# A change to a kernel

A Trainium2 kernel in Tile for eight cores. Each change is traced through the code before it is run; then its result is given, and at the end why.

## The inputs

From the reference program:

~~~python
D_MODEL = 1024
BATCH = 1
SEQ = 1024
DEPTH = 1
CHUNK = 64
N_META = 16
Q_BLOCK = 128
SB_HEADS = 8
SB_HEAD_DIM = 64
SB_WIDTH = SB_HEADS * SB_HEAD_DIM
SB_SCALE = SB_HEAD_DIM ** -0.5
HG_HEADS = 4
HG_KEY_DIM = 128
HG_VAL_DIM = 128
HG_KEY_WIDTH = HG_HEADS * HG_KEY_DIM
HG_VAL_WIDTH = HG_HEADS * HG_VAL_DIM
HG_SCALE = HG_KEY_DIM ** -0.5
N_BRANCH = 2
SPLIT_SIZES = (SB_WIDTH, SB_WIDTH, SB_WIDTH, SB_WIDTH,
               HG_KEY_WIDTH, HG_KEY_WIDTH, HG_VAL_WIDTH, HG_VAL_WIDTH,
               D_MODEL, D_MODEL)
IN_COLS = sum(SPLIT_SIZES)
EPS = 1e-6
kernel_name = "hybrid_stickbreak_hgrn2_block"
_drawn_inputs = setup_float32
def setup_float32(seed: int = 0) -> dict:
    key = jax.random.key(0)
    ks = jax.random.split(key, 10)
    f32 = jnp.float32
    x = jax.random.normal(ks[0], (BATCH, SEQ, D_MODEL), f32)
    meta = jax.random.normal(ks[1], (N_META, D_MODEL), f32)
    norm_g = 1.0 + 0.02 * jax.random.normal(ks[2], (DEPTH, D_MODEL), f32)
    w_in = jax.random.normal(ks[3], (DEPTH, D_MODEL, IN_COLS), f32) * D_MODEL ** -0.5
    w_sb_out = jax.random.normal(ks[4], (DEPTH, SB_WIDTH, D_MODEL), f32) * SB_WIDTH ** -0.5
    w_hg_out = jax.random.normal(ks[5], (DEPTH, HG_VAL_WIDTH, D_MODEL), f32) * HG_VAL_WIDTH ** -0.5
    w_out = jax.random.normal(ks[6], (DEPTH, D_MODEL, D_MODEL), f32) * D_MODEL ** -0.5
    hg_norm_g = 1.0 + 0.02 * jax.random.normal(ks[7], (DEPTH, HG_VAL_WIDTH), f32)
    hg_lb_logits = 0.1 * jax.random.normal(ks[8], (DEPTH + 1, HG_KEY_WIDTH), f32)
    final_norm_g = 1.0 + 0.02 * jax.random.normal(ks[9], (D_MODEL,), f32)
    return {"x": x, "meta": meta, "norm_g": norm_g, "w_in": w_in, "w_sb_out": w_sb_out,
            "w_hg_out": w_hg_out, "w_out": w_out, "hg_norm_g": hg_norm_g,
            "hg_lb_logits": hg_lb_logits, "final_norm_g": final_norm_g}
def setup_float32(seed=0):
    import zlib
    import numpy as np
    out = dict(_drawn_inputs(seed))
    spreads = {}
    factors = {'meta': 4.542,
     'norm_g': 5.076,
     'hg_norm_g': 8.0,
     'hg_lb_logits': 8.0,
     'final_norm_g': 2.851}
    for name, (base, spread) in spreads.items():
        noise = np.random.default_rng([zlib.crc32(name.encode()), seed]).standard_normal(out[name].shape)
        drawn = base * np.exp(spread * noise) if base else spread * noise
        out[name] = __import__('jax').numpy.asarray(drawn.astype(out[name].dtype))
    for name, factor in factors.items():
        out[name] = (out[name] * factor).astype(out[name].dtype)
    return out
def setup_inputs():
    return {k: jnp.asarray(v).astype(jnp.bfloat16) for k, v in setup_float32(0).items()}
~~~

## The kernel

This version passes the check below.

~~~python
from contextlib import ExitStack
import ml_dtypes
import numpy as np
import concourse.bass as bass
import concourse.tile as tile
from concourse import mybir
from concourse.replica_groups import get_cc_xor_peer_info
F32 = mybir.dt.float32
BF = mybir.dt.bfloat16
I32 = mybir.dt.int32
AF = mybir.ActivationFunctionType
OP = mybir.AluOpType
GROUPS = [list(range(8))]
EPS = 1e-6
NEG = -30000.0
LEVELS = (1, 2, 4, 8, 16)
def input_shard_spec():
    return {
        "hg_norm_g": (None, ("core_a", "core_b")),
        "hg_lb_logits": (None, ("core_a", "core_b")),
    }
def _const_block():
    p = np.arange(128)[:, None]
    c = np.arange(128)[None, :]
    ident = (p == c).astype(np.float32)
    negtri = -(p > c).astype(np.float32)
    negones = -np.ones((128, 128), np.float32)
    maskneg = np.where(p >= c, NEG, 0.0).astype(np.float32)
    q = p % 32
    t = np.arange(32)[None, :]
    ms = [(q == t)]
    for B in LEVELS:
        ms.append((q // (2 * B) == t // (2 * B)) & (q % (2 * B) < B) & (t % (2 * B) >= B))
    return np.concatenate([ident, -ident, negtri, negones, maskneg] + [m.astype(np.float32) for m in ms], axis=1)
def kernel(tc: tile.TileContext, ins: dict, outs: list) -> None:
    nc = tc.nc
    x, meta, w_in = ins["x"], ins["meta"], ins["w_in"]
    out = outs[0]
    consts_d = nc.inline_tensor(_const_block().astype(ml_dtypes.bfloat16), name="cblk")
    fl_np = np.zeros((8, 2), np.float32)
    fl_np[0::2, 0] = 1.0
    fl_np[1::2, 1] = 1.0
    flags_d = nc.inline_tensor(fl_np, name="cflags")
    with ExitStack() as es:
        es.enter_context(tc.manual_schedule(engines={mybir.EngineType.SP, mybir.EngineType.Activation, mybir.EngineType.PE, mybir.EngineType.DVE, mybir.EngineType.Pool}))
        pid = nc.sync.partition_id()
        hg, half = pid // 2, pid % 2
        pid_v = nc.vector.partition_id()
        half_v = pid_v % 2
        cp = es.enter_context(tc.sbuf_pool(name="cp", bufs=1))
        wp = es.enter_context(tc.sbuf_pool(name="wp", bufs=1))
        big = es.enter_context(tc.sbuf_pool(name="big", bufs=1))
        xp = es.enter_context(tc.sbuf_pool(name="xp", bufs=3))
        sm = es.enter_context(tc.sbuf_pool(name="sm", bufs=4))
        wk = es.enter_context(tc.sbuf_pool(name="wk", bufs=3))
        pp = es.enter_context(tc.psum_pool(name="pp", bufs=1))
        def mm_tile(name):
            return pp.tile([128, 512], F32, name=name, tag="mm", bufs=4)
        uAB = big.tile([128, 16, 512], BF, name="uAB", tag="u16")
        uA, uB = uAB[:, 0:8, :], uAB[:, 8:16, :]
        pair = es.enter_context(ExitStack())
        srecv = big.tile([128, 8, 128], BF, name="srecv")
        cx = pair.enter_context(tc.collective(replica_groups=GROUPS, shared_outs=[uB, srecv[:]], sems=2))
        xsem, ssem = cx.sems
        cst = cp.tile([128, 640 + 192], BF, name="cst")
        ident = cst[:, 0:128]
        negident = cst[:, 128:256]
        negtri = cst[:, 256:384]
        negones = cst[:, 384:512]
        maskneg = cst[:, 512:640]
        gT = cp.tile([128, 8], BF, name="gT")
        def load_cols(dst, start, n):
            nc.sync.dma_start(out=dst, in_=w_in[0, :, bass.ds(start, n)].rearrange("(k p) c -> p k c", p=128))
        xt = [None] * 9
        def load_x(i):
            t = xp.tile([128, 1024], BF, name="xt", tag="xt", bufs=10)
            if i == 4:
                nc.sync.dma_start(out=t[0:16, :], in_=meta[:, :])
            else:
                nc.sync.dma_start(out=t[:], in_=x[0, bass.ds(half * 512 + 128 * i, 128), :])
            xt[i] = t
        wf = wp.tile([128, 8, 128], BF, name="wf", tag="wf")
        wq = wp.tile([128, 8, 128], BF, name="wq", tag="wq")
        wig = wp.tile([128, 8, 256], BF, name="wig", tag="wig")
        wqk = wp.tile([128, 8, 128], BF, name="wqk", tag="wqk")
        wgv = wp.tile([128, 8, 128], BF, name="wgv", tag="wgv")
        load_x(0)
        load_x(1)
        load_x(4)
        nc.scalar.dma_start(out=cst[:], in_=consts_d[:, :])
        nc.scalar.dma_start(out=gT[:], in_=ins["norm_g"][0, :].rearrange("(k p) -> p k", p=128))
        pid_a = nc.scalar.partition_id()
        half_a = pid_a % 2
        load_x(2)
        load_x(3)
        load_cols(wq[:], hg * 128 + 2048, 128)
        lbl = cp.tile([128, 2], BF, name="lbl")
        nc.sync.dma_start(out=lbl[:], in_=ins["hg_lb_logits"].rearrange("a k -> k a"))
        gv = cp.tile([128, 128], BF, name="gv")
        nc.sync.dma_start(out=gv[:], in_=ins["hg_norm_g"][0:1, :].broadcast_to([128, 128]))
        load_cols(wf[:], hg * 128 + 2560, 128)
        load_cols(wig[:, :, 0:128], hg * 128 + 3072, 128)
        load_cols(wig[:, :, 128:256], hg * 128 + 3584, 128)
        load_cols(wqk[:, :, 0:64], pid * 64, 64)
        load_cols(wqk[:, :, 64:128], pid * 64 + 512, 64)
        load_cols(wgv[:, :, 0:64], pid * 64 + 1536, 64)
        load_cols(wgv[:, :, 64:128], pid * 64 + 1024, 64)
        flg = cp.tile([128, 2], F32, name="flg")
        nc.sync.dma_start(out=flg[:], in_=flags_d[bass.ds(pid, 1), :].broadcast_to([128, 2]))
        wgs = []
        def load_gate(k):
            nc.sync.dma_start(out=wgs[k][:], in_=w_in[0, :, 4096 + 512 * k:4608 + 512 * k].rearrange("(k p) c -> p k c", p=128))
        for k in range(4):
            wgs.append(wp.tile([128, 8, 512], BF, name="wg", tag="wg", bufs=4))
        wso = wp.tile([128, 4, 1024], BF, name="wso")
        who = wp.tile([128, 4, 1024], BF, name="who")
        def rsqrt_newton(name, x, w):
            z = sm.tile([128, w], F32, name="z" + name, tag="z" + name, bufs=1)
            t = sm.tile([128, w], F32, name="t" + name, tag="t" + name, bufs=1)
            nc.vector.tensor_scalar(out=z[:].bitcast(I32), in0=x.bitcast(I32), scalar1=-0.5, scalar2=1597463007.0, op0=OP.mult, op1=OP.add)
            for k in range(2):
                nc.vector.scalar_tensor_tensor(out=t[:], in0=z[:], scalar=1.0 if k == 0 else 0.25, in1=z[:], op0=OP.mult, op1=OP.mult)
                nc.vector.tensor_tensor(out=t[:], in0=t[:], in1=x, op=OP.mult)
                nc.vector.scalar_tensor_tensor(out=z[:], in0=t[:], scalar=3.0, in1=z[:], op0=OP.subtract, op1=OP.mult)
            return z
        warm = wk.tile([128, 512], BF, name="warm", tag="W", bufs=4)
        nc.vector.memset(warm[:], 0.0)
        epst = cp.tile([128, 1], F32, name="epst")
        nc.vector.memset(epst[:], EPS)
        nc.scalar.preload_act_table_set("natural_log_exp_and_others")
        Sf = big.tile([128, 528], F32, name="Sf")
        nc.vector.memset(Sf[:], 1.0)
        AT = big.tile([128, 4, 128], BF, name="AT")
        nc.vector.memset(AT[:], 0.0)
        qT = big.tile([128, 1040], BF, name="qT")
        kT = big.tile([128, 1040], BF, name="kT")
        vn = big.tile([128, 9, 128], BF, name="vn")
        for t in (qT, kT):
            nc.vector.memset(t[64:128, :].bitcast(F32), 0.0)
        nc.vector.memset(vn[:].bitcast(F32), 0.0)
        qb = {}
        kb = {}
        for B in (0,) + LEVELS + (32, 64):
            qb[B] = big.tile([128, 512], BF, name=f"qb{B}", tag=f"qb{B}")
            kb[B] = big.tile([128, 512], BF, name=f"kb{B}", tag=f"kb{B}")
            if B in LEVELS:
                nc.gpsimd.memset(qb[B][:], 0.0)
                nc.gpsimd.memset(kb[B][:], 0.0)
        gfull = cp.tile([128, 8, 128], BF, name="gfull")
        nc.gpsimd.tensor_copy(out=gfull[:], in_=gT[:].unsqueeze(2).broadcast_to([128, 8, 128]))
        lbd = cp.tile([128, 1], F32, name="lbd")
        nc.gpsimd.tensor_tensor(out=lbd[:], in0=lbl[:, 0:1], in1=lbl[:, 1:2], op=OP.subtract)
        uM = big.tile([128, 8, 16], BF, name="uM")
        rows = [128, 128, 128, 128, 16]
        xst, ptt = {}, {}
        ssb = sm.tile([128, 9], F32, name="ssb", tag="ssb", bufs=1)
        lnb = sm.tile([128, 9], F32, name="lnb", tag="lnb", bufs=1)
        rsb = sm.tile([128, 9], F32, name="rsb", tag="rsb", bufs=1)
        nc.vector.memset(ssb[:, 4:5], 1.0)
        def sumsq(i):
            n = rows[i]
            if i == 1:
                junk = wk.tile([128, 1024], BF, name="junkv", tag="tmp", bufs=3)
                nc.vector.scalar_tensor_tensor(out=junk[0:n, :], in0=xt[i][0:n, :], scalar=1.0 / 1024, in1=xt[i][0:n, :], op0=OP.mult, op1=OP.mult, accum_out=ssb[0:n, i:i + 1])
            else:
                junk = wk.tile([128, 1024], BF, name="junk", tag="junk", bufs=1)
                nc.scalar.activation(out=junk[0:n, :], in_=xt[i][0:n, :], func=AF.Square, scale=1.0 / 32, accum_out=ssb[0:n, i:i + 1])
        def rstd(a, b):
            nc.scalar.activation(out=lnb[:, a:b], in_=ssb[:, a:b], func=AF.Ln, bias=epst[:])
            nc.scalar.activation(out=rsb[:, a:b], in_=lnb[:, a:b], func=AF.Exp, scale=-0.5)
        def scale(i):
            n = rows[i]
            xst[i] = xp.tile([128, 1024], BF, name="xs", tag="xs", bufs=3)
            nc.vector.tensor_scalar(out=xst[i][0:n, :], in0=xt[i][0:n, :], scalar1=rsb[0:n, i:i + 1], scalar2=None, op0=OP.mult)
        def transp(i):
            n = rows[i]
            ptt[i] = pp.tile([128, 8, 128], BF, name="ptr", tag="ptr", bufs=2)
            for k in range(8):
                nc.tensor.transpose(ptt[i][:, k, 0:n], xst[i][0:n, 128 * k:128 * k + 128], ident[0:n, 0:n])
        def evac(i):
            n = rows[i]
            if i == 4:
                dst = uM[:]
            else:
                dst = uA[:, :, 128 * i:128 * i + 128]
            nc.vector.tensor_tensor(out=dst, in0=ptt[i][:, :, 0:n], in1=gfull[:, :, 0:n], op=OP.mult)
        pw = mm_tile("pw")
        def warm_up(k):
            for _ in range(k):
                nc.tensor.matmul(pw[:], warm[:, 0:128], warm[:], start=True, stop=True)
        warm_up(11)
        def proj(ps, w, u, n):
            for k in range(8):
                nc.tensor.matmul(ps, w[:, k, :], u[:, k, 0:n], start=(k == 0), stop=(k == 7))
        sumsq(0)
        rstd(0, 1)
        sumsq(1)
        rstd(1, 2)
        sumsq(2)
        rstd(2, 3)
        sumsq(3)
        rstd(3, 4)
        sumsq(4)
        rstd(4, 5)
        scale(0)
        transp(0)
        warm_up(2)
        scale(1)
        transp(1)
        warm_up(2)
        evac(0)
        scale(2)
        transp(2)
        warm_up(2)
        evac(1)
        scale(3)
        transp(3)
        evac(2)
        evac(3)
        scale(4)
        thl = cp.tile([128, 1], F32, name="thl")
        nc.scalar.activation(out=thl[:], in_=lbd[:], func=AF.Tanh, scale=0.5)
        psq = mm_tile("psq")
        proj(psq[:, 0:256], wq, uA, 256)
        for k in range(8):
            nc.tensor.matmul(psq[:, 256:512], wq[:, k, :], uA[:, k, 256:512], start=(k == 0), stop=(k == 7))
        transp(4)
        evac(4)
        c0 = cp.tile([128, 1], F32, name="c0")
        nc.vector.tensor_scalar(out=c0[:], in0=thl[:], scalar1=0.25, scalar2=0.75, op0=OP.mult, op1=OP.add)
        c1 = cp.tile([128, 1], F32, name="c1")
        nc.vector.tensor_scalar(out=c1[:], in0=thl[:], scalar1=-0.25, scalar2=0.25, op0=OP.mult, op1=OP.add)
        nc1 = cp.tile([128, 1], F32, name="nc1")
        nc.vector.tensor_scalar(out=nc1[:], in0=thl[:], scalar1=0.25, scalar2=-0.25, op0=OP.mult, op1=OP.add)
        for arm in tc.SwitchCoreId([mybir.EngineType.Pool], n=128):
            to = get_cc_xor_peer_info(arm.logical, 1, node_id_4=arm.node_id_4)
            cx.remote_dma(uB, uA, remote_sem=xsem, pid=to.peer_pid, routing_id=to.peer_routing_id, dma_engine_mask=to.peer_dma_mask)
        gvs = cp.tile([128, 128], BF, name="gvs")
        nc.gpsimd.tensor_scalar(out=gvs[:], in0=gv[:], scalar1=0.5 ** 5 * 128.0 ** -0.5, scalar2=None, op0=OP.mult)
        def pair_done():
            cx.wait_inc(xsem, 16, acquire=[uB])
        sig = big.tile([128, 528], F32, name="sig", tag="sig")
        qf = big.tile([128, 512], F32, name="qf")
        sq = wk.tile([128, 512], F32, name="sq", tag="tmp", bufs=3)
        nc.scalar.activation(out=sq[:], in_=psq[:], func=AF.Tanh, scale=0.5)
        nc.vector.scalar_tensor_tensor(out=qf[:], in0=sq[:], scalar=1.0, in1=psq[:], op0=OP.add, op1=OP.mult)
        for k in range(4):
            nc.vector.tensor_copy(out=wgs[k][:, 0, 0:1], in_=qf[:, 0:1])
            load_gate(k)
        psf = mm_tile("psf")
        proj(psf[:], wf, uA, 512)
        psm = mm_tile("psm")
        proj(psm[:, 0:16], wf, uM, 16)
        nc.scalar.activation(out=sig[:, 16:528], in_=psf[:], func=AF.Tanh, scale=0.5)
        nc.scalar.activation(out=sig[:, 0:16], in_=psm[:, 0:16], func=AF.Tanh, scale=0.5)
        f = big.tile([128, 528], F32, name="f")
        kk = big.tile([128, 528], F32, name="kk")
        nc.scalar.activation(out=kk[:], in_=sig[:], func=AF.Identity, scale=nc1[:], bias=c1[:])
        nc.vector.tensor_scalar(out=f[:], in0=sig[:], scalar1=c1[:], scalar2=c0[:], op0=OP.mult, op1=OP.add)
        nc.gpsimd.tensor_scalar(out=kk[:, 0:16], in0=kk[:, 0:16], scalar1=flg[:, 0:1], scalar2=None, op0=OP.mult)
        def level(B):
            a = 0 if B <= 8 else 16
            na = (528 - a) // (2 * B)
            def v(t, off):
                return t[:, off:].rearrange("p (n h b) -> p n h b", h=2, b=B)
            nc.gpsimd.tensor_tensor(out=v(qb[B], 0)[:, :, 1, :], in0=v(qf, 0)[:, :, 1, :], in1=v(f, 16)[:, :, 1, :], op=OP.mult)
            if B == 1:
                nc.vector.tensor_copy(out=v(kb[B], 0)[:, :, 0, :], in_=v(kk, 16)[:, :, 0, :])
            else:
                nc.vector.tensor_tensor(out=v(kb[B], 0)[:, :, 0, :], in0=v(kk, 16)[:, :, 0, :], in1=v(Sf, 16)[:, :, 0, :], op=OP.mult)
            Sv, Pv = v(Sf, a), v(f, a)
            sh = [128, na, B]
            if B == 1:
                nc.vector.tensor_copy(out=Sv[:, :, 0, :], in_=Pv[:, :, 1, :])
            else:
                nc.vector.tensor_tensor(out=Sv[:, :, 0, :], in0=Sv[:, :, 0, :], in1=Pv[:, :, 1, B - 1:B].broadcast_to(sh), op=OP.mult)
            nc.vector.tensor_tensor(out=Pv[:, :, 1, :], in0=Pv[:, :, 1, :], in1=Pv[:, :, 0, B - 1:B].broadcast_to(sh), op=OP.mult)
        inat = big.tile([128, 5, 128], BF, name="inat")
        gn = big.tile([128, 4, 128], BF, name="gn")
        sgvs = []
        def ig_pair(c2):
            ps = mm_tile("psi")
            for c in range(2):
                o = 256 * c2 + 128 * c
                for k in range(8):
                    nc.tensor.matmul(ps[:, 256 * c:256 * c + 256], uA[:, k, o:o + 128], wig[:, k, :], start=(k == 0), stop=(k == 7))
            pv = ps[:].rearrange("p (c w v) -> p c w v", c=2, w=2)
            sgg = wk.tile([128, 256], F32, name="sgg", tag="sgg", bufs=2)
            sgv = sgg[:].rearrange("p (c v) -> p c v", c=2)
            nc.scalar.activation(out=sgv, in_=pv[:, :, 1, :], func=AF.Tanh, scale=0.5)
            nc.scalar.activation(out=inat[:, 1 + 2 * c2:3 + 2 * c2, :], in_=pv[:, :, 0, :], func=AF.Copy)
            sgvs.append((sgv, pv))
        def ig_gate(c2):
            sgv, pv = sgvs[c2]
            nc.vector.scalar_tensor_tensor(out=sgv, in0=sgv, scalar=1.0, in1=pv[:, :, 1, :], op0=OP.add, op1=OP.mult)
        def ig_gn(c2):
            nc.gpsimd.tensor_tensor(out=gn[:, 2 * c2:2 * c2 + 2, :], in0=sgvs[c2][0], in1=gvs[:].unsqueeze(1).broadcast_to([128, 2, 128]), op=OP.mult)
        level(1)
        level(2)
        uO = big.tile([128, 8, 128], BF, name="uO")
        ig_pair(0)
        ig_gate(0)
        level(4)
        ig_pair(1)
        psm = mm_tile("psm")
        for k in range(8):
            nc.tensor.matmul(psm[0:16, 0:128], uM[:, k, :], wig[:, k, 0:128], start=(k == 0), stop=(k == 7))
        nc.scalar.activation(out=inat[0:16, 0, :], in_=psm[0:16, 0:128], func=AF.Copy)
        pair_done()
        ig_gate(1)
        level(8)
        nc.vector.tensor_copy(out=uO[:, :, bass.ds(half_v * 64, 64)], in_=uA[:, :, bass.ds(pid_v * 64, 64)])
        nc.vector.tensor_copy(out=uO[:, :, bass.ds(64 - half_v * 64, 64)], in_=uB[:, :, bass.ds(pid_v * 64, 64)])
        level(16)
        vT = big.tile([64, 1040], BF, name="vT", tag="vT")
        sgT = big.tile([64, 1040], BF, name="sgT")
        sgd = {}
        def sb_qk(u, fa):
            ps = mm_tile("ps")
            proj(ps[:], wqk, u, 512)
            nc.scalar.activation(out=qT[0:64, bass.ds(fa * 512 + 16, 512)], in_=ps[0:64, :], func=AF.Copy, scale=0.125)
            nc.scalar.activation(out=kT[0:64, bass.ds(fa * 512 + 16, 512)], in_=ps[64:128, :], func=AF.Copy)
        def sb_gv(u, fa, fv, middle=None):
            ps = mm_tile("ps")
            for k in range(8):
                if k == 4 and middle:
                    middle()
                nc.tensor.matmul(ps[:], wgv[:, k, :], u[:, k, :], start=(k == 0), stop=(k == 7))
            sgm = wk.tile([64, 512], F32, name="sgm", tag="tmp", bufs=3)
            nc.scalar.activation(out=sgm[:], in_=ps[0:64, :], func=AF.Tanh, scale=0.5)
            nc.scalar.activation(out=vT[:, bass.ds(fa * 512 + 16, 512)], in_=ps[64:128, :], func=AF.Copy, scale=0.25)
            return lambda: nc.vector.scalar_tensor_tensor(out=sgT[:, bass.ds(fv * 512 + 16, 512)], in0=sgm[:], scalar=1.0, in1=ps[0:64, :], op0=OP.add, op1=OP.mult)
        sb_qk(uA, half_a)
        level(32)
        fin = sb_gv(uA, half_a, half_v)
        level(64)
        kS = big.tile([128, 528], BF, name="kS")
        nc.vector.tensor_tensor(out=kS[:], in0=kk[:], in1=Sf[:], op=OP.mult)
        Pf = f
        fin()
        qP = big.tile([128, 512], BF, name="qP")
        nc.gpsimd.tensor_tensor(out=qP[:], in0=qf[:], in1=Pf[:, 16:528], op=OP.mult)
        nc.gpsimd.tensor_copy(out=qb[0][:], in_=qf[:])
        nc.gpsimd.tensor_copy(out=kb[0][:], in_=kk[:, 16:528])
        ig_gn(0)
        ig_gn(1)
        sb_qk(uB, 1 - half_a)
        def hg_tile(name):
            return pp.tile([128, 512], F32, name=name, tag="hg", bufs=1)
        kSn = big.tile([128, 5, 128], BF, name="kSn")
        ptk = pp.tile([128, 8, 128], BF, name="ptb", tag="hg", bufs=1)
        def kS_transposes():
            nc.tensor.transpose(ptk[0:16, 0, :], kS[:, 0:16], ident)
            for c in range(4):
                nc.tensor.transpose(ptk[:, 1 + c, :], kS[:, 16 + 128 * c:144 + 128 * c], ident)
        fin = sb_gv(uB, 1 - half_a, 1 - half_v, kS_transposes)
        nc.vector.tensor_copy(out=kSn[0:16, 0, :], in_=ptk[0:16, 0, :])
        nc.vector.tensor_copy(out=kSn[:, 1:5, :], in_=ptk[:, 1:5, :])
        pS = hg_tile("pS")
        nc.tensor.matmul(pS[:, 0:128], kSn[0:16, 0, :], inat[0:16, 0, :], start=True, stop=True)
        pD = pp.tile([128, 512], F32, name="pD", tag="pav", bufs=1)
        for c in range(4):
            nc.tensor.matmul(pD[:, 128 * c:128 * c + 128], kSn[:, 1 + c, :], inat[:, 1 + c, :], start=True, stop=True)
        S1 = big.tile([128, 128], F32, name="S1")
        send = big.tile([128, 128], BF, name="send")
        nc.vector.tensor_copy(out=S1[:], in_=pS[:, 0:128])
        cur = S1
        for c in range(4):
            last = 16 + 128 * c + 127
            nx = send if c == 3 else wk.tile([128, 128], F32, name="Sl", tag="Sl", bufs=2)
            nc.vector.scalar_tensor_tensor(out=nx[:], in0=cur[:], scalar=Pf[:, last:last + 1], in1=pD[:, 128 * c:128 * c + 128], op0=OP.mult, op1=OP.add)
            cur = nx
        inc = cx.remote_dma_broadcast_einops(srecv[:], send[:], remote_sem=ssem, repeat="R p f -> S p R f")
        fin()
        D = big.tile([128, 512], F32, name="D")
        nc.vector.tensor_copy(out=D[:], in_=pD[:])
        wo = wp.tile([128, 8, 1024], BF, name="wo")
        for t in (who, wso, wo):
            nc.vector.tensor_copy(out=t[:, 0, 0:1], in_=D[:, 0:1])
        nc.sync.dma_start(out=who[:], in_=ins["w_hg_out"][0].rearrange("(r p) c -> p r c", p=128))
        nc.sync.dma_start(out=wso[:], in_=ins["w_sb_out"][0].rearrange("(r p) c -> p r c", p=128))
        nc.sync.dma_start(out=wo[:], in_=ins["w_out"][0].rearrange("(r p) c -> p r c", p=128))
        gfin = cp.tile([128, 1024], BF, name="gfin")
        nc.sync.dma_start(out=gfin[:], in_=ins["final_norm_g"][:].unsqueeze(0).broadcast_to([128, 1024]))
        xown = big.tile([128, 1024], BF, name="xown")
        for g in range(2):
            nc.sync.dma_start(out=xown[64 * g:64 * g + 64, :], in_=x[0, bass.ds(pid * 64 + 512 * g, 64), :])
        sgate = big.tile([128, 16, 128], BF, name="sgate")
        gate_ps = {}
        def gate_mm(c4, lo=0, hi=4):
            if lo == 0:
                gate_ps[c4] = pp.tile([128, 512], F32, name="gps", tag="ptr", bufs=2)
            for c in range(lo, hi):
                for k in range(8):
                    nc.tensor.matmul(gate_ps[c4][:, 128 * c:128 * c + 128], wgs[c4][:, k, 128 * c:128 * c + 128], uO[:, k, :], start=(k == 0), stop=(k == 7))
        def gate_act(c4):
            nc.scalar.activation(out=sgate[:, 4 * c4:4 * c4 + 4, :], in_=gate_ps[c4][:].rearrange("p (c t) -> p c t", t=128), func=AF.Tanh, scale=0.5)
        a2 = None
        def intra(b0, lv):
            nonlocal a2
            pa = hg_tile("pa") if b0 == 0 else pp.tile([128, 512], F32, name="pa2", tag="pav", bufs=1)
            for bi, B in enumerate(lv):
                for c in range(4):
                    for j in range(4):
                        o = 128 * c + 32 * j
                        nc.tensor.matmul(pa[32 * j:32 * j + 32, 128 * bi + 32 * c:128 * bi + 32 * c + 32], kb[B][:, o:o + 32], qb[B][:, o:o + 32], start=True, stop=True, tile_position=(0, 32 * j))
            nl = len(lv)
            am = wk.tile([128, 4, 4, 32], F32, name="am", tag="tmp", bufs=3)
            mk = cst[:, 640 + 32 * b0:640 + 32 * (b0 + nl)].rearrange("p (l t) -> p l t", t=32).unsqueeze(2).broadcast_to([128, nl, 4, 32])
            nc.vector.tensor_tensor(out=am[:, 0:nl, :, :], in0=pa[:, 0:128 * nl].rearrange("p (l c t) -> p l c t", l=nl, t=32), in1=mk, op=OP.mult)
            if b0 == 0:
                a2 = wk.tile([128, 2, 4, 32], F32, name="a2", tag="sgg", bufs=2)
                nc.gpsimd.tensor_tensor(out=a2[:], in0=am[:, 0:2, :, :], in1=am[:, 2:4, :, :], op=OP.add)
            else:
                nc.gpsimd.tensor_tensor(out=a2[:], in0=a2[:], in1=am[:, 0:2, :, :], op=OP.add)
        def intra_fin():
            for j in range(4):
                sl = slice(32 * j, 32 * j + 32)
                nc.gpsimd.tensor_tensor(out=AT[sl, :, sl], in0=a2[sl, 0, :, :], in1=a2[sl, 1, :, :], op=OP.add)
        def intra_big():
            pa = hg_tile("pa")
            for c in range(4):
                for j in (0, 2):
                    o = 128 * c + 32 * j
                    nc.tensor.matmul(pa[32 * j:32 * j + 32, 32 * c:32 * c + 32], kb[32][:, o:o + 32], qb[32][:, o + 32:o + 64], start=True, stop=True, tile_position=(0, 32 * j))
            for c in range(4):
                o = 128 * c
                nc.tensor.matmul(pa[0:64, 128 + 64 * c:192 + 64 * c], kb[64][:, o:o + 64], qb[64][:, o + 64:o + 128], start=True, stop=True)
            for j in (0, 2):
                nc.vector.tensor_copy(out=AT[32 * j:32 * j + 32, :, 32 * j + 32:32 * j + 64], in_=pa[32 * j:32 * j + 32, 0:128].rearrange("p (c t) -> p c t", t=32))
            nc.vector.tensor_copy(out=AT[0:64, :, 64:128], in_=pa[0:64, 128:384].rearrange("p (c t) -> p c t", t=64))
        LS = {}
        AC = {}
        slots = []
        spare = [(big, "sig"), (wp, "wf"), (wp, "wqk"), (wp, "wgv"), (wp, "wig"), (big, "vT"), (xp, "xs"), (xp, "xs"), (xp, "xs")]
        def half_slot():
            if not slots:
                if spare:
                    pool, tag = spare.pop()
                    pair = pool.tile([128, 1024], BF, name="S" + tag, tag=tag, bufs=3 if tag == "xs" else 1)
                else:
                    pair = xp.tile([128, 1024], BF, name="S", tag="xt", bufs=10)
                slots.extend([pair[:, 512:1024], pair[:, 0:512]])
            return slots.pop()
        Zp = {}
        def scores(g, j):
            t0 = max(16 + 512 * g, 128 * j)
            t1 = 528 + 512 * g
            n = 128 if j < 8 else 16
            ps = mm_tile("pz")
            d1 = min(t1, 128 * j + 128)
            diag = d1 > t0
            nc.tensor.matmul(ps[0:n, 0:t1 - t0], kT[:, 128 * j:128 * j + n], qT[:, t0:t1], start=True, stop=not diag)
            if diag:
                nc.tensor.matmul(ps[0:n, 0:d1 - t0], ident[0:n, 0:n], maskneg[0:n, t0 - 128 * j:d1 - 128 * j], start=False, stop=True)
            Zp[g, j] = (ps, diag, t0, t1 - t0, n)
        def soft(g, j):
            ps, diag, t0, w, n = Zp[g, j]
            S, L = half_slot(), half_slot()
            if g == 0 or diag:
                nc.scalar.activation(out=S[0:n, 0:w], in_=ps[0:n, 0:w], func=AF.Softplus)
                nc.scalar.activation(out=L[0:n, 0:w], in_=ps[0:n, 0:w], func=AF.Softplus, scale=-1.0)
            else:
                spf = wk.tile([128, 512], F32, name="spf", tag="tmp", bufs=3)
                nc.scalar.activation(out=spf[0:n, 0:w], in_=ps[0:n, 0:w], func=AF.Softplus)
                nc.vector.tensor_tensor(out=L[0:n, 0:w], in0=spf[0:n, 0:w], in1=ps[0:n, 0:w], op=OP.subtract)
                nc.gpsimd.tensor_copy(out=S[0:n, 0:w], in_=spf[0:n, 0:w])
            LS[g, j] = (S, L, t0, w, n)
        def accum(g, j):
            S1_, _, u0, uw, un = LS[g, j + 1]
            if (g, j + 1) in AC:
                a = half_slot()
                pa_, pu0, puw = AC[g, j + 1]
                if pu0 > u0:
                    nc.vector.tensor_copy(out=a[:, 0:pu0 - u0], in_=S1_[:, 0:pu0 - u0])
                nc.vector.tensor_tensor(out=a[:, pu0 - u0:uw], in0=S1_[:, pu0 - u0:uw], in1=pa_[:, 0:puw], op=OP.add)
                AC[g, j] = (a, u0, uw)
            elif un < 128:
                a = xp.tile([128, 16], BF, name=f"ac{g}_{j}", tag=f"ac{g}_{j}", bufs=1)
                nc.vector.memset(a[:], 0.0)
                nc.vector.tensor_copy(out=a[0:un, 0:uw], in_=S1_[0:un, 0:uw])
                AC[g, j] = (a, u0, uw)
            else:
                AC[g, j] = (S1_, u0, uw)
        psm = mm_tile("psm")
        proj(psm[:, 0:16], wqk, uM, 16)
        proj(psm[:, 16:32], wgv, uM, 16)
        nc.scalar.activation(out=kT[0:64, 0:16], in_=psm[64:128, 0:16], func=AF.Copy)
        nc.scalar.activation(out=vT[:, 0:16], in_=psm[64:128, 16:32], func=AF.Copy, scale=0.25)
        scores(1, 3)
        scores(1, 2)
        gate_mm(0)
        scores(1, 1)
        scores(1, 0)
        ptv = pp.tile([128, 9, 64], BF, name="ptv", tag="hg", bufs=1)
        for j in range(9):
            n = 128 if j < 8 else 16
            nc.tensor.transpose(ptv[0:n, j, :], vT[:, 128 * j:128 * j + n], ident[0:64, 0:64])
        for j in (3, 2, 1, 0):
            soft(1, j)
        nc.scalar.activation(out=vn[:, 0:8, 0:64], in_=ptv[:, 0:8, :], func=AF.Copy)
        nc.scalar.activation(out=vn[0:16, 8, 0:64], in_=ptv[0:16, 8, :], func=AF.Copy)
        cx.wait_inc(ssem, inc, acquire=[srecv[:]])
        pair.close()
        intra(0, (0, 1, 2, 4))
        intra(4, (8, 16))
        intra_fin()
        def score(g, j):
            scores(g, j)
            soft(g, j)
        Sc = []
        def hg_state():
            cur = big.tile([128, 128], F32, name="Sin")
            nc.vector.scalar_tensor_tensor(out=cur[:].unsqueeze(1), in0=srecv[:, bass.ds(pid_v // 2 * 2, 1), :], scalar=flg[:, 1:2], in1=S1[:].unsqueeze(1), op0=OP.mult, op1=OP.add)
            for c in range(4):
                sb_ = wk.tile([128, 128], BF, name="Sb", tag="Sb", bufs=4)
                nc.vector.tensor_copy(out=sb_[:], in_=cur[:])
                Sc.append(sb_)
                if c < 3:
                    last = 16 + 128 * c + 127
                    nx = wk.tile([128, 128], F32, name="Sl2", tag="Sl2", bufs=2)
                    nc.vector.scalar_tensor_tensor(out=nx[:], in0=cur[:], scalar=Pf[:, last:last + 1], in1=D[:, 128 * c:128 * c + 128], op0=OP.mult, op1=OP.add)
                    cur = nx
        def hg_out_mm():
            po = hg_tile("po")
            for c in range(4):
                nc.tensor.matmul(po[:, 128 * c:128 * c + 128], AT[:, c, :], inat[:, 1 + c, :], start=True, stop=False)
                nc.tensor.matmul(po[:, 128 * c:128 * c + 128], qP[:, 128 * c:128 * c + 128], Sc[c][:], start=False, stop=True)
            return po
        yhT = big.tile([128, 512], BF, name="yhT", tag="kb1")
        yh = big.tile([128, 4, 128], BF, name="yh", tag="qb1")
        hss = sm.tile([128, 4], F32, name="hss", tag="hss", bufs=1)
        def hg_square(po):
            for c in range(4):
                junk = wk.tile([128, 1024], BF, name="junk", tag="junk", bufs=1)
                nc.scalar.activation(out=junk[:, 0:128], in_=po[:, 128 * c:128 * c + 128], func=AF.Square, scale=0.5 / 128.0, accum_out=hss[:, c:c + 1])
        def hg_norm(po):
            nc.vector.tensor_scalar(out=hss[:], in0=hss[:], scalar1=EPS, scalar2=None, op0=OP.add)
            hsd = rsqrt_newton("h", hss[:], 4)
            for c in range(4):
                nc.vector.scalar_tensor_tensor(out=yh[:, c, :], in0=po[:, 128 * c:128 * c + 128], scalar=hsd[:, c:c + 1], in1=gn[:, c, :], op0=OP.mult, op1=OP.mult)
        def hg_transpose():
            ptr = pp.tile([128, 8, 128], BF, name="ptb", tag="hg", bufs=1)
            for c in range(4):
                nc.tensor.transpose(ptr[:, c, :], yh[:, c, :], ident)
            nc.vector.tensor_copy(out=yhT[:], in_=ptr[:, 0:4, :].rearrange("p c t -> p (c t)"))
        for j in (8, 7, 6, 5):
            score(1, j)
            accum(1, j - 1)
        intra_big()
        gate_mm(1, 0, 1)
        score(1, 4)
        accum(1, 3)
        hg_state()
        gate_mm(1, 1, 2)
        score(0, 4)
        accum(0, 3)
        accum(1, 2)
        score(0, 3)
        accum(0, 2)
        accum(1, 1)
        gate_mm(1, 2, 3)
        score(0, 2)
        accum(0, 1)
        accum(1, 0)
        po = hg_out_mm()
        gate_mm(1, 3, 4)
        score(0, 1)
        accum(0, 0)
        hg_square(po)
        score(0, 0)
        gate_act(0)
        hg_norm(po)
        every = big.tile([128, 8, 1024], BF, name="every", tag="u16")
        nc.gpsimd.memset(every[:].bitcast(F32), 0.0)
        ysT = wp.tile([64, 8, 2, 64], BF, name="ysT", tag="wq")
        Wt = {}
        def weights(g, j):
            S, L, t0, w, n = LS[g, j]
            pe = mm_tile("pe")
            nc.tensor.matmul(pe[0:n, 0:w], negident[0:n, 0:n], L[0:n, 0:w], start=True, stop=False)
            more = (g, j) in AC
            nc.tensor.matmul(pe[0:n, 0:w], negtri[0:n, 0:n], S[0:n, 0:w], start=False, stop=not more)
            if more:
                a, u0, uw = AC[g, j]
                nc.tensor.matmul(pe[0:n, u0 - t0:w], negones[:, 0:n], a[:, 0:uw], start=False, stop=True)
            Wt[g, j] = wk.tile([128, 512], BF, name="W", tag="W", bufs=4)
            nc.scalar.activation(out=Wt[g, j][0:n, 0:w], in_=pe[0:n, 0:w], func=AF.Exp)
        seq = [(1, j) for j in (4, 3, 2, 1, 0, 5, 6, 7, 8)] + [(0, j) for j in range(5)]
        pavs = {1: pp.tile([128, 512], F32, name="pav", tag="pav", bufs=1)}
        def av(i):
            g, j = seq[i]
            S, L, t0, w, n = LS[g, j]
            first = i == 0 or seq[i - 1][0] != g
            last = i + 1 == len(seq) or seq[i + 1][0] != g
            g0 = 16 + 512 * g
            if first and g == 0:
                pavs[0] = mm_tile("pav0")
            nc.tensor.matmul(pavs[g][:, t0 - g0:512], vn[0:n, j, :], Wt[g, j][0:n, 0:w], start=first, stop=last)
            if last:
                nc.vector.tensor_tensor(out=ysT[:, :, g, :], in0=pavs[g][0:64, :].rearrange("p (s t) -> p s t", t=64), in1=sgT[:, 16 + 512 * g:528 + 512 * g].rearrange("p (s t) -> p s t", t=64), op=OP.mult)
        for i in range(len(seq)):
            weights(*seq[i])
            if i == 1:
                gate_act(1)
            if i == 2:
                gate_mm(2)
                hg_transpose()
            if i == 4:
                gate_act(2)
            if i == 6:
                gate_mm(3)
            if i == 8:
                gate_act(3)
            if i >= 2:
                av(i - 2)
        av(len(seq) - 2)
        av(len(seq) - 1)
        nc.scalar.preload_act_table_set("natural_log_exp_and_others")
        yhr = big.tile([128, 8, 64], BF, name="yhr")
        ysr = big.tile([64, 8, 128], BF, name="ysr")
        with tc.collective(replica_groups=GROUPS, shared_outs=[yhr[:], ysr[:]], sems=2) as cc:
            r1, r2 = cc.sems
            i1 = cc.remote_dma_broadcast_einops(yhr[:], yhT[:].rearrange("p (s t) -> p s t", s=8), remote_sem=r1, rearrange="R p S t -> S p R t")
            i2 = cc.remote_dma_broadcast_einops(ysr[:], ysT[:].rearrange("p s g t -> p s (g t)"), remote_sem=r2, rearrange="R p S t -> S p R t")
            cc.wait_inc(r1, i1, acquire=[yhr[:]])
            cc.wait_inc(r2, i2, acquire=[ysr[:]])
        def merge_and_project():
            ys2 = big.tile([128, 4, 128], BF, name="ys2")
            ysv = ysr[:].rearrange("p (r two) t -> p r two t", two=2)
            nc.vector.tensor_copy(out=ys2[0:64, :, :], in_=ysv[:, :, 0, :])
            nc.vector.tensor_copy(out=ys2[64:128, :, :], in_=ysv[:, :, 1, :])
            mT = wp.tile([128, 8, 128], BF, name="mT", tag="wqk")
            t2s = []
            pfs = []
            for n2 in range(2):
                pf = pp.tile([128, 512], F32, name=f"pf{n2}", tag="ptr", bufs=2)
                nc.tensor.matmul(pf[:], ident, xown[:, 512 * n2:512 * n2 + 512], start=True, stop=False)
                pfs.append(pf)
            for c2 in range(2):
                p2 = mm_tile("p2")
                for c in range(4):
                    ct = 4 * c2 + c
                    for r in range(4):
                        nc.tensor.matmul(p2[:, 128 * c:128 * c + 128], who[:, r, 128 * ct:128 * ct + 128], yhr[:, 2 * r:2 * r + 2, :], start=(r == 0), stop=(r == 3))
                t2 = wk.tile([128, 512], BF, name="t2", tag="t2", bufs=2)
                nc.vector.scalar_tensor_tensor(out=t2[:], in0=sgate[:, 8 + 4 * c2:12 + 4 * c2, :].rearrange("p c t -> p (c t)"), scalar=1.0, in1=p2[:], op0=OP.add, op1=OP.mult)
                t2s.append(t2)
            for c2 in range(2):
                p1 = mm_tile("p1")
                for c in range(4):
                    ct = 4 * c2 + c
                    for r in range(4):
                        nc.tensor.matmul(p1[:, 128 * c:128 * c + 128], wso[:, r, 128 * ct:128 * ct + 128], ys2[:, r, :], start=(r == 0), stop=(r == 3))
                t1 = wk.tile([128, 512], BF, name="t1", tag="t1", bufs=1)
                nc.vector.scalar_tensor_tensor(out=t1[:], in0=sgate[:, 4 * c2:4 * c2 + 4, :].rearrange("p c t -> p (c t)"), scalar=1.0, in1=p1[:], op0=OP.add, op1=OP.mult)
                nc.vector.tensor_tensor(out=mT[:, 4 * c2:4 * c2 + 4, :].rearrange("p c t -> p (c t)"), in0=t1[:], in1=t2s[c2][:], op=OP.add)
            for c2 in range(2):
                for n2 in range(2):
                    for ct in range(4 * c2, 4 * c2 + 4):
                        nc.tensor.matmul(pfs[n2][:], mT[:, ct, :], wo[:, ct, 512 * n2:512 * n2 + 512], start=False, stop=(ct == 7))
            fss = sm.tile([128, 2], F32, name="fss", tag="fss", bufs=1)
            hg_ = wp.tile([128, 1024], F32, name="hf", tag="wig")
            for n2 in range(2):
                sl = slice(512 * n2, 512 * n2 + 512)
                junk = wk.tile([128, 1024], BF, name="junk", tag="junk", bufs=1)
                nc.scalar.activation(out=junk[:, 0:512], in_=pfs[n2][:], func=AF.Square, scale=1.0 / 32, accum_out=fss[:, n2:n2 + 1])
                nc.vector.tensor_tensor(out=hg_[:, sl], in0=pfs[n2][:], in1=gfin[:, sl], op=OP.mult)
            fv = sm.tile([128, 1], F32, name="fv", tag="fv", bufs=1)
            nc.gpsimd.tensor_tensor(out=fv[:], in0=fss[:, 0:1], in1=epst[:], op=OP.add)
            fln = sm.tile([128, 1], F32, name="fln", tag="fln", bufs=1)
            nc.scalar.activation(out=fln[:], in_=fss[:, 1:2], func=AF.Ln, bias=fv[:])
            fsd = sm.tile([128, 1], F32, name="fsd", tag="fsd", bufs=1)
            nc.scalar.activation(out=fsd[:], in_=fln[:], func=AF.Exp, scale=-0.5)
            ob = wp.tile([128, 1024], BF, name="ob", tag="wgv")
            nc.vector.tensor_scalar(out=ob[:, 0:512], in0=hg_[:, 0:512], scalar1=fsd[:], scalar2=None, op0=OP.mult)
            nc.scalar.activation(out=ob[:, 512:1024], in_=hg_[:, 512:1024], func=AF.Copy, scale=fsd[:])
            return ob
        with tc.collective(replica_groups=GROUPS, shared_outs=[every[:]], sems=4) as cc:
            ob = merge_and_project()
            sems = list(cc.sems)
            for arm in tc.SwitchCoreId([mybir.EngineType.Pool], n=128):
                rank = arm.logical % 8
                if rank == 0:
                    cc.wait_entry_barrier(synchronizes=[every[:]])
                for h in range(4):
                    cs = slice(256 * h, 256 * h + 256)
                    if rank == 0:
                        total = sum(get_cc_xor_peer_info(arm.logical + q, q, node_id_4=arm.node_id_4).peer_dma_mask.bit_count() for q in range(1, 8))
                        cc.wait_inc(sems[h], total, acquire=[every[:, :, cs]])
                    else:
                        to = get_cc_xor_peer_info(arm.logical, rank, node_id_4=arm.node_id_4)
                        cc.remote_dma(every[:, rank, cs], ob[:, cs], remote_sem=sems[h], pid=to.peer_pid, routing_id=to.peer_routing_id, dma_engine_mask=to.peer_dma_mask)
        for g in range(2):
            gs = slice(64 * g, 64 * g + 64)
            nc.sync.dma_start(out=out[0, 512 * g:512 * g + 64, :], in_=ob[gs, :])
        for h in range(4):
            cs = slice(256 * h, 256 * h + 256)
            for g in range(2):
                gs = slice(64 * g, 64 * g + 64)
                (nc.scalar if g else nc.sync).dma_start(out=out[0, 512 * g + 64:512 * g + 512, cs].rearrange("(r t) c -> t r c", t=64), in_=every[gs, 1:8, cs])
~~~

## The check

Each version is built for the chip and then run in the instruction-level simulator with its race detector on. The run must end, and the outputs must be finite and agree with the reference within bounds. A version can fail by a data race, a semaphore race, a deadlock, NaN or inf, wrong values, a read of memory that it has not written, or a refusal by the build. The simulator fills memory that was never written with NaN and refuses most reads of bytes that still belong to an earlier tile. Tile gives a tile its slot at its first write; tiles of one tag take their slots in the order in which the code first writes them, while other ready work may be reordered; a deadlock over slots is found when the kernel is built.

## Change 1, to the kernel above

~~~diff
--- before.py
+++ after.py
@@ -320,11 +320,9 @@
             proj(ps[:], wqk, u, 512)
             nc.scalar.activation(out=qT[0:64, bass.ds(fa * 512 + 16, 512)], in_=ps[0:64, :], func=AF.Copy, scale=0.125)
             nc.scalar.activation(out=kT[0:64, bass.ds(fa * 512 + 16, 512)], in_=ps[64:128, :], func=AF.Copy)
-        def sb_gv(u, fa, fv, middle=None):
+        def sb_gv(u, fa, fv):
             ps = mm_tile("ps")
             for k in range(8):
-                if k == 4 and middle:
-                    middle()
                 nc.tensor.matmul(ps[:], wgv[:, k, :], u[:, k, :], start=(k == 0), stop=(k == 7))
             sgm = wk.tile([64, 512], F32, name="sgm", tag="tmp", bufs=3)
             nc.scalar.activation(out=sgm[:], in_=ps[0:64, :], func=AF.Tanh, scale=0.5)
@@ -347,15 +345,25 @@
         sb_qk(uB, 1 - half_a)
         def hg_tile(name):
             return pp.tile([128, 512], F32, name=name, tag="hg", bufs=1)
+        sgate = big.tile([128, 16, 128], BF, name="sgate")
+        gate_ps = {}
+        def gate_mm(c4, lo=0, hi=4):
+            if lo == 0:
+                gate_ps[c4] = pp.tile([128, 512], F32, name="gps", tag="ptr", bufs=2)
+            for c in range(lo, hi):
+                for k in range(8):
+                    nc.tensor.matmul(gate_ps[c4][:, 128 * c:128 * c + 128], wgs[c4][:, k, 128 * c:128 * c + 128], uO[:, k, :], start=(k == 0), stop=(k == 7))
+        def gate_act(c4):
+            nc.scalar.activation(out=sgate[:, 4 * c4:4 * c4 + 4, :], in_=gate_ps[c4][:].rearrange("p (c t) -> p c t", t=128), func=AF.Tanh, scale=0.5)
         kSn = big.tile([128, 5, 128], BF, name="kSn")
         ptk = pp.tile([128, 8, 128], BF, name="ptb", tag="hg", bufs=1)
-        def kS_transposes():
-            nc.tensor.transpose(ptk[0:16, 0, :], kS[:, 0:16], ident)
-            for c in range(4):
-                nc.tensor.transpose(ptk[:, 1 + c, :], kS[:, 16 + 128 * c:144 + 128 * c], ident)
-        fin = sb_gv(uB, 1 - half_a, 1 - half_v, kS_transposes)
+        fin = sb_gv(uB, 1 - half_a, 1 - half_v)
+        for c in range(-1, 4):
+            lo, n = (0, 16) if c < 0 else (16 + 128 * c, 128)
+            nc.tensor.transpose(ptk[0:n, 1 + c, :], kS[:, lo:lo + n], ident)
         nc.vector.tensor_copy(out=kSn[0:16, 0, :], in_=ptk[0:16, 0, :])
         nc.vector.tensor_copy(out=kSn[:, 1:5, :], in_=ptk[:, 1:5, :])
+        gate_mm(0, 0, 2)
         pS = hg_tile("pS")
         nc.tensor.matmul(pS[:, 0:128], kSn[0:16, 0, :], inat[0:16, 0, :], start=True, stop=True)
         pD = pp.tile([128, 512], F32, name="pD", tag="pav", bufs=1)
@@ -385,16 +393,6 @@
         xown = big.tile([128, 1024], BF, name="xown")
         for g in range(2):
             nc.sync.dma_start(out=xown[64 * g:64 * g + 64, :], in_=x[0, bass.ds(pid * 64 + 512 * g, 64), :])
-        sgate = big.tile([128, 16, 128], BF, name="sgate")
-        gate_ps = {}
-        def gate_mm(c4, lo=0, hi=4):
-            if lo == 0:
-                gate_ps[c4] = pp.tile([128, 512], F32, name="gps", tag="ptr", bufs=2)
-            for c in range(lo, hi):
-                for k in range(8):
-                    nc.tensor.matmul(gate_ps[c4][:, 128 * c:128 * c + 128], wgs[c4][:, k, 128 * c:128 * c + 128], uO[:, k, :], start=(k == 0), stop=(k == 7))
-        def gate_act(c4):
-            nc.scalar.activation(out=sgate[:, 4 * c4:4 * c4 + 4, :], in_=gate_ps[c4][:].rearrange("p (c t) -> p c t", t=128), func=AF.Tanh, scale=0.5)
         a2 = None
         def intra(b0, lv):
             nonlocal a2
@@ -432,7 +430,7 @@
         LS = {}
         AC = {}
         slots = []
-        spare = [(big, "sig"), (wp, "wf"), (wp, "wqk"), (wp, "wgv"), (wp, "wig"), (big, "vT"), (xp, "xs"), (xp, "xs"), (xp, "xs")]
+        spare = [(big, "vT"), (big, "sig"), (wp, "wf"), (wp, "wqk"), (wp, "wgv"), (wp, "wig"), (xp, "xs"), (xp, "xs"), (xp, "xs")]
         def half_slot():
             if not slots:
                 if spare:
@@ -489,17 +487,11 @@
         nc.scalar.activation(out=vT[:, 0:16], in_=psm[64:128, 16:32], func=AF.Copy, scale=0.25)
         scores(1, 3)
         scores(1, 2)
-        gate_mm(0)
+        gate_mm(0, 2, 4)
         scores(1, 1)
         scores(1, 0)
-        ptv = pp.tile([128, 9, 64], BF, name="ptv", tag="hg", bufs=1)
-        for j in range(9):
-            n = 128 if j < 8 else 16
-            nc.tensor.transpose(ptv[0:n, j, :], vT[:, 128 * j:128 * j + n], ident[0:64, 0:64])
         for j in (3, 2, 1, 0):
             soft(1, j)
-        nc.scalar.activation(out=vn[:, 0:8, 0:64], in_=ptv[:, 0:8, :], func=AF.Copy)
-        nc.scalar.activation(out=vn[0:16, 8, 0:64], in_=ptv[0:16, 8, :], func=AF.Copy)
         cx.wait_inc(ssem, inc, acquire=[srecv[:]])
         pair.close()
         intra(0, (0, 1, 2, 4))
@@ -544,31 +536,39 @@
             for c in range(4):
                 nc.tensor.transpose(ptr[:, c, :], yh[:, c, :], ident)
             nc.vector.tensor_copy(out=yhT[:], in_=ptr[:, 0:4, :].rearrange("p c t -> p (c t)"))
-        for j in (8, 7, 6, 5):
-            score(1, j)
-            accum(1, j - 1)
+        hg_state()
+        score(1, 8)
+        score(1, 7)
+        ptv = pp.tile([128, 9, 64], BF, name="ptv", tag="pav", bufs=1)
+        for j in range(9):
+            n = 128 if j < 8 else 16
+            nc.tensor.transpose(ptv[0:n, j, :], vT[:, 128 * j:128 * j + n], ident[0:64, 0:64])
+        score(1, 6)
+        score(1, 5)
         intra_big()
         gate_mm(1, 0, 1)
         score(1, 4)
-        accum(1, 3)
-        hg_state()
+        for j in (7, 6, 5, 4, 3):
+            accum(1, j)
         gate_mm(1, 1, 2)
         score(0, 4)
         accum(0, 3)
         accum(1, 2)
         score(0, 3)
+        po = hg_out_mm()
         accum(0, 2)
         accum(1, 1)
         gate_mm(1, 2, 3)
         score(0, 2)
         accum(0, 1)
         accum(1, 0)
-        po = hg_out_mm()
-        gate_mm(1, 3, 4)
         score(0, 1)
         accum(0, 0)
+        nc.scalar.activation(out=vn[:, 0:8, 0:64], in_=ptv[:, 0:8, :], func=AF.Copy)
+        nc.scalar.activation(out=vn[0:16, 8, 0:64], in_=ptv[0:16, 8, :], func=AF.Copy)
+        score(0, 0)
+        gate_mm(1, 3, 4)
         hg_square(po)
-        score(0, 0)
         gate_act(0)
         hg_norm(po)
         every = big.tile([128, 8, 1024], BF, name="every", tag="u16")
@@ -603,7 +603,7 @@
             weights(*seq[i])
             if i == 1:
                 gate_act(1)
-            if i == 2:
+            if i == 3:
                 gate_mm(2)
                 hg_transpose()
             if i == 4:
@@ -612,8 +612,9 @@
                 gate_mm(3)
             if i == 8:
                 gate_act(3)
-            if i >= 2:
-                av(i - 2)
+            if i >= 3:
+                av(i - 3)
+        av(len(seq) - 3)
         av(len(seq) - 2)
         av(len(seq) - 1)
         nc.scalar.preload_act_table_set("natural_log_exp_and_others")
~~~

### Trace

1. Hunks in order.
 - `sb_gv` loses `middle` and its mid-loop call; it touches `ps` (tag `mm`).
 - `sgate`, `gate_ps`, `gate_mm` and `gate_act` are defined before `kSn`. The kS transposes become a loop after `sb_gv(uB, ...)` into `ptk` (tag `hg`). `gate_mm(0, 0, 2)` is added, writing a `ptr` bank.
 - The old definitions are removed.
 - `spare` has `(big, "vT")` moved from fourth-last to first.
 - `gate_mm(0)` becomes `gate_mm(0, 2, 4)`; the `ptv` block and both `vn` copies leave this place.
 - `hg_state()` moves up; `ptv` goes to tag `pav` after `score(1, 7)`; the accums of g=1 are batched; `hg_out_mm()` moves up; the `vn` copies come after `accum(0, 0)`; `gate_mm(1, 3, 4)` and `hg_square` come after `score(0, 0)`.
 - In the weights loop, `gate_mm(2)` and `hg_transpose()` move to i == 3; `av` lags by 3, with a third tail call.

2. kS loop. For c=-1, `lo, n = (0, 16)` writes `ptk[0:16, 0, :]` from `kS[:, 0:16]`. For c=0 it writes slot 1 from columns 16..143, and for c=3 slot 4 from 400..527. These are the removed slices exactly. Each transpose is bf16 with 128 contiguous elements, so the pairing rule for 2-byte transposes in the Trainium skill's "PSUM — Partial Sum Buffer" page puts every element at its own address. `sb_gv` has exactly one caller that passed a fourth argument, and it is changed too.

3. Early `gate_mm(0, 0, 2)`. Does it read anything not yet written? `uO` is filled by two DVE copies before `level(16)`, covering columns `half_v * 64` and `64 - half_v * 64`, so all 128. `wgs[0]` is loaded by `load_gate(k)` after `psq`, and its DMA depends only on the DVE poke. `gate_ps`, `sgate` and `wgs` exist at the call.

4. Splitting gate 0. Does the later `start=True` in columns 256:512 of the bank harm columns 0:256? That PSUM page says the flag clears written-bits over the bank's written quadrants and not data. Groups c=0 and c=1 each ended at k=7 before, and nothing adds to them later. The sums survive until `gate_act(0)`. The same holds for gate 1, done one c at a time.

5. Tag `ptr`, two slots: ptt0..ptt4, gps0, gps1, gps2, gps3, pf0, pf1. gps0 needs ptt3, read by `evac(3)`, long before. gps2 (i=3) needs `gate_act(0)`, which ACT issues before the loop. gps3 (i=6) needs `gate_act(1)` at i=1, and its last input `gate_mm(1, 3, 4)` is before the loop. `gate_act(2)` at i=4 follows `gate_mm(2)` at i=3. pf0 needs `gate_act(2)`, pf1 needs `gate_act(3)`. No cycle.

6. Tag `hg`, one slot: ptk, pS, pa, pa (big), po, ptb. pS waits for the two kSn copies on DVE, which need only the transposes. The gate matmuls between them on PE do not depend on pS. pa waits for the `S1` copy. po waits for the AT copies of `intra_big`; ptb waits for `hg_norm`.

7. Tag `pav`, one slot: pD, pa2, ptv, pav. Is the new occupant a deadlock? ptv's transposes wait for the DVE `am` product of `intra(4, (8, 16))`, queued before. pav's first write is `av(0)` at i=3; it waits for the `vn` copies on ACT, which precede the `score(0, 0)` softplus. Those copies wait only for the ptv transposes, earlier on PE. pD's readers (the state chain and `D`) precede intra. The tag closes.

8. vT's lifetime. ptv reads `vT` after `score(1, 7)`, so a reuse of its slot that comes before in code waits for that read, and closes a cycle if the read needs work queued behind it. `spare.pop()` takes from the end, and each `soft` takes two halves, one pair. soft(1,3), (1,2), (1,1) take the three xs slots; (1,0) takes wig; (1,8) wgv; (1,7) wqk. Then come the transposes. (1,6) takes wf, (1,5) sig, (1,4) vT. The accums are deferred past `score(1, 4)`, so no half shifts this count. The write into SvT waits for the release of vT behind the nine transposes. Without the list change, vT would have gone to (1,0), too early; the reorder prevents that.

9. The other early reuses. wig's last reader is the inat matmul for `uM`, before `sb_qk(uA)`. wqk and wgv are last read by the `psm` projections before `scores(1, 3)`. wf and sig are done by `level(1)`. Later tenants: hf (wig), mT (wqk) and ob (wgv) come after the last `weights`, as PE reaches them.

10. Pair count. There are 14 softs at 2 halves, 28; accum(1,6) to (1,0) take 7; accum(0,2) to (0,0) take 3. That is 38 halves, 19 pairs: 9 spares and 10 from tag `xt`. With 10 slots, five hold the loaded rows; the last five pairs reuse those rows after `scale`. No pair is asked to recycle another pair.

11. Accum order. `for j in (7, 6, 5, 4, 3)`: accum(1,7) uses LS[1,8] (un=16), making the ac tile with a memset first. accum(1,6) uses LS[1,7] and AC[1,7]; u0=896, pu0=1024, so columns 0:128 copy and 128:144 add. accum(1,3) uses LS[1,4], written by `score(1, 4)` just before. (1,2), (1,1) and (1,0) follow in chain. Each input exists first.

12. `hg_state()` early. It reads `srecv`, acquired by `cx.wait_inc(ssem, inc, ...)` above, and `flg`, `S1`, `D`, `Pf`, all older. Could DVE standing there stop a send on another core? Every core's `send` is made before its own wait, and no later work feeds it. The four `Sb` tiles fit `bufs=4`. The mm slots of pz(1,3) to (1,0) are freed by DVE subtracts queued before.

13. `hg_out_mm()` after `score(0, 3)`. AT's blocks come from `intra_fin` (Pool) and `intra_big` (DVE), both earlier in code; Sc from `hg_state`; qP from Pool. po stays until `hg_square` and `hg_norm`; nothing asks for `hg` meanwhile.

14. The lag of 3 against `W`, bufs=4. At trip i, Wt[i] replaces Wt[i-4], whose reader `av(i-4)` was issued at trip i-1. At trip 4, exp(4) waits for av(0), issued at trip 3 behind `hg_transpose`. That waits for yh on DVE, which waits for `hg_square` on ACT, before the loop. No loop back to exp(4). The last trip, 13, runs av(10); the tail calls 11, 12, 13 complete the 14.

15. Tag `mm` at the end. pav0 is first written at trip 12, after pe12; pe13 follows, then two p2 and two p1. The second p1 is the fifth tile after pav0, and one of the two p1 needs pav0's slot, freed by the DVE product of av(13), which depends on nothing later. `vn` is complete before av(0): the DVE memset covers columns 64:128, the ACT copies 0:64.

16. Weighing. No fault was met in data, slots or queues, and no semaphore code changed. The riskiest new access is the late read of `vT` by ptv, closed by the `spare` list with `(big, "vT")` first and by accums placed after `score(1, 4)`. Next is ptv in `pav`, closed by the `vn` copies ahead of the loop. A pass is expected.

Verdict before the run: it passes the check (chance of passing: 93 in 100).

### Result

The version passed the check.

## Why change 1 passed

A near version deadlocked:

~~~text
concourse.bass_interp.DeadlockException: Deadlock detected!
Tile SvT_770 (needed by I-774, InstTensorCopy from kernel.py::465) is waiting for a slot of tag 'vT' of pool 'big' (bufs=1); all of that tag's slots are held by vT_587.
Tile ptv_916 (needed by I-917, InstMatmult from kernel.py::545) is waiting for a slot of tag 'pav' of pool 'pp' (bufs=1); all of that tag's slots are held by pa2_845.
If the tiles on a line above must be live at the same time, raise bufs= for their tag or give some of them another tag.
Core 0, ins I-775, InstRemoteWaitInc from kernel.py::495 deadlocked waiting for instruction I-774, InstTensorCopy from kernel.py::465 to start in instruction I-775
[cut]
~~~

From that version to this one:

~~~diff
--- before.py
+++ after.py
@@ -431,5 +431,5 @@
         AC = {}
         slots = []
-        spare = [(big, "sig"), (wp, "wf"), (wp, "wqk"), (wp, "wgv"), (wp, "wig"), (big, "vT"), (xp, "xs"), (xp, "xs"), (xp, "xs")]
+        spare = [(big, "vT"), (big, "sig"), (wp, "wf"), (wp, "wqk"), (wp, "wgv"), (wp, "wig"), (xp, "xs"), (xp, "xs"), (xp, "xs")]
         def half_slot():
             if not slots:
~~~

The place most likely to break was the slot of `vT`. `ptv` now reads `vT` only after `score(1, 7)`, so no `half_slot()` pair may claim that slot earlier if the read needs work queued behind that pair's first write. `spare.pop()` takes from the end. The three xs slots serve (1,3), (1,2) and (1,1). In the passing list, (1,0), (1,8) and (1,7) take wig, wgv and wqk; (1,6) and (1,5) take wf and sig; (1,4) takes vT, after the transposes.

In the near version `(big, "vT")` was the fourth pop, so `soft(1, 0)` got it. The message matches: SvT waits for the slot held by vT_587, and ptv_916 waits for `pav`, held by pa2_845. I-774 is likely the `nc.gpsimd.tensor_copy` of `soft(1, 0)`, since I-775 is the remote wait written next.

The cycle closes as follows. `vT` is released only after the ptv transposes; they need pa2 released by the `am` product on DVE. That product likely stands behind the `soft(1, 0)` subtract, which needs SvT. The rule, from the message and code, is that a bufs=1 tag gives no slot until the earlier tile's last reader is done. Tile found this while building, so nothing reached a chip.

The trace in hindsight. Step 8 decided it: it counted the pops and said that without the list change "vT would have gone to (1,0), too early", which the near version's deadlock bears out. Step 7 supplies the other half, that ptv waits for pa2's reader. The 38 halves, 19 pairs and 10 `xt` slots recount correctly, as do the lag of 3 against four `W` slots and the widths 128 and 16 in `accum(1, 6)`.

The pass settles, in the build, the doubts on `pav`, `hg`, `ptr` and `W` slots. It settles nothing about the chip, which was not run.

To carry over. When a read of a tile is moved later in a manually ordered kernel, count which later tile pops its bufs=1 slot, and check that this first write comes after the moved read and that the read does not itself need work queued behind that write.
